# A change to a kernel

A Trainium2 kernel in raw Bass. Each change is traced through the code before it is run; then its result is given, and at the end why.

## The inputs

From the reference program:

~~~python
D_MODEL = 1024
BATCH = 1
SEQ = 512
DEPTH = 2
GRID_W = 64
D_MIX = D_MODEL
ATTN_WIDTH = D_MIX // 2
SSD_WIDTH = D_MIX - ATTN_WIDTH
HEAD_DIM = 64
N_Q_HEADS = ATTN_WIDTH // HEAD_DIM
N_KV_HEADS = 2
KV_WIDTH = N_KV_HEADS * HEAD_DIM
Q_BLOCK = 128
ROPE_THETA = 10000.0
ROPE_AXIS_DIM = HEAD_DIM // 2
SSD_HEAD_DIM = 64
SSD_HEADS = SSD_WIDTH // SSD_HEAD_DIM
SSD_GROUPS = 2
D_STATE = 128
D_CONV = 5
CONV_PAD = D_CONV // 2
CHUNK = 128
CONV_CH = SSD_WIDTH + 2 * SSD_GROUPS * D_STATE
DT_MIN = 0.001
DT_MAX = 0.1
D_IN_PROJ = ATTN_WIDTH + 2 * KV_WIDTH + SSD_WIDTH + CONV_CH + 2 * SSD_HEADS
D_FF = -(-8 * D_MODEL // (3 * 256)) * 256
EPS = 1e-6
CTX_LEN = 256
RMS_EPS = 1e-6
N_MOD = 6
SHORT_W = 3
HY_WIDTH = 512
HY_EMB = 33
HY_FF = 64
HY_FAST = 0.3
HY_SLOW = 1.5
HY_TARGET = 1e-2
HY_SHIFT = 0.05
ML_HEADS = 4
ML_HEAD_DIM = 128
ML_WIDTH = ML_HEADS * ML_HEAD_DIM
ML_CHUNK = 64
IN0_COLS = 3 * HY_WIDTH + 4 * ML_WIDTH + 4 * ML_HEADS
MLA_HEADS = 8
MLA_NOPE = 128
def setup_inputs(seed=0):
    out = dict(first_inputs(seed))
    for name, value in second_inputs(seed + 1).items():
        if name != "x":
            out[name + "_2"] = value
    return out
def setup_inputs(seed=0):
    import zlib
    import numpy as np
    out = dict(_drawn_inputs(seed))
    spreads = {}
    factors = {'q_norm_w': 8.0,
     'k_norm_w': 8.0,
     'conv_b': 3.528,
     'ssd_norm_w': 3.073,
     'norm_ffn_w': 3.036,
     'final_norm_w': 2.734,
     'ctx_2': 2.999,
     'ada_b_0_2': 2.719,
     'norm_mix_0_2': 8.0,
     'norm_ffn_0_2': 31.701,
     'hy_conv_b_2': 8.0,
     'hy_fb1_2': 8.0,
     'hy_fb2_2': 8.0,
     'hy_freq_2': 8.0,
     'ml_norm_g_2': 200.0,
     'ffn_conv_b_0_2': 49.492,
     'ada_b_1_2': 3.098,
     'norm_mix_1_2': 38.583,
     'norm_ffn_1_2': 48.178,
     'mla_q_norm_2': 47.778,
     'mla_kv_norm_2': 59.402,
     'ffn_conv_b_1_2': 64.0,
     'final_norm_2': 24.664,
     'ml_conv_w_2': 8.0,
     'ml_gate_b_2': 3.432}
    for name, (base, spread) in spreads.items():
        noise = np.random.default_rng([zlib.crc32(name.encode()), seed]).standard_normal(out[name].shape)
        drawn = base * np.exp(spread * noise) if base else spread * noise
        out[name] = jnp.asarray(drawn.astype(out[name].dtype))
    for name, factor in factors.items():
        out[name] = (out[name] * factor).astype(out[name].dtype)
    return out
~~~

## The kernel

This version passes the check below. Parts that the changes do not touch are left out, as marked.

~~~python
from contextlib import ExitStack, contextmanager
from itertools import count
import numpy as np
import concourse.bass as bass
from concourse import mybir
F32 = mybir.dt.float32
F32R = mybir.dt.float32r
ALU = mybir.AluOpType
ACT = mybir.ActivationFunctionType
AX = mybir.AxisListType
P = 128
D = 1024
KT = D // P
CTX, SEQ = 256, 512
TOK = CTX + SEQ
LAT = slice(CTX, TOK)
LT = SEQ // P
FF = 2816
FT = FF // P
HALF = FT // 2
# ... lines 21 to 24 left out
SEGS = [(0, CTX), (CTX, SEQ)]
# ... lines 26 to 32 left out
    first = FIRST_SEMAPHORE
# ... lines 34 to 45 left out
class Ring:
    def __init__(self, nc, ctx, tiles):
# ... lines 48 to 51 left out
        self.arrived = [ctx.enter_context(nc.semaphore("weights_arrived_even", num=100)),
                        ctx.enter_context(nc.semaphore("weights_arrived_odd", num=101))]
# ... lines 54 to 76 left out
    def products(self, pe, n, outs, pairs, before=None):
# ... lines 78 to 89 left out
class Modulation:
    def __init__(self, nc, ctx, weights, out, place):
# ... lines 92 to 95 left out
        self.arrived = [ctx.enter_context(nc.semaphore("ada_even", num=105)),
                        ctx.enter_context(nc.semaphore("ada_odd", num=106))]
# ... lines 98 to 100 left out
        self.first = {}
# ... lines 102 to 126 left out
        self.Z, self.w, self.shift, self.n = Z, weights, shift, weights.shape[0]
# ... lines 128 to 167 left out
        self.segs, self.cuts, self.base = segs, cuts, base
        self.total = sum(w for _, w in segs)
        self.at = [sum(w for _, w in segs[:p]) for p in range(len(segs))]
# ... lines 171 to 185 left out
class Line:
    def __init__(self, nc, K, R, place, M=None, mix=()):
        self.nc, self.K, self.R, self.place, self.M = nc, K, R, place, M
        self.mix = dict.fromkeys(mix)
        self.counts = dict.fromkeys(SIGNALS, 0)
        self.first = R.at
        self.tiles = 0
        self.banks = None
    def take(self, name, n):
        base = self.counts[name]
# ... lines 196 to 207 left out
    def buffer(self, name, shape, offset, dtype=F32):
        return self.nc.alloc_sbuf_tensor_at(unique(name), shape, dtype, offset=self.place + offset)
# ... lines 210 to 254 left out
        self.Z, self.segs, self.after = Z, segs, after
# ... lines 256 to 260 left out
        self.before = 0
    def use(self, tiles):
        self.before = tiles
    def sums(self, pe):
        Z, S = self.Z, self.Z.K["squares"][:, self.span]
# ... lines 266 to 273 left out
        Z = self.Z
# ... lines 275 to 278 left out
        Z = self.Z
# ... lines 280 to 283 left out
        Z = self.Z
# ... lines 285 to 293 left out
        Z = self.Z
# ... lines 295 to 321 left out
        self.Z, self.x, self.span, self.H, self.arrived = Z, x, span, H, arrived
# ... lines 323 to 327 left out
        Z, H, S = self.Z, self.H, self.Z.K["squares"]
# ... lines 329 to 340 left out
        Z, H, S = self.Z, self.H, self.Z.K["squares"][:, self.span]
# ... lines 342 to 354 left out
class Residual(Stage):
    def __init__(self, Z, tiles, rhs, x, segs, gate=None, scaled=False, H=None, squares=False, after=None, kept=None,
                 ada=False, twice=None, shifts=None):
        self.shifts = shifts
        self.Z, self.n, self.rhs, self.x, self.segs, self.gate = Z, tiles, rhs, x, segs, gate
        self.scaled, self.H, self.squares, self.after, self.kept, self.ada = scaled, H, squares, after, kept, ada
        self.twice = twice
        self.first, self.t0 = Z.take_tiles(tiles)
# ... lines 363 to 379 left out
    def square(self, act, j):
        out = self.sq[:, j % 2] if j else self.total
        if self.twice:
            act.activation(out[:, 0:TOK], self.x[:, j], ACT.Square)
            return act.activation(out[:, TOK:TOK + SEQ], self.x[:, j, LAT], ACT.Square,
                                  scale=self.twice.weight[:, j:j + 1])
        return act.activation(out, self.x[:, j, self.span], ACT.Square)
    def sync(self, sp):
        Z = self.Z
# ... lines 389 to 395 left out
        Z = self.Z
# ... lines 397 to 406 left out
        Z, H = self.Z, self.H
# ... lines 408 to 422 left out
        Z, H = self.Z, self.H
# ... lines 424 to 448 left out
                    last = dve.tensor_tensor(self.tmp[:, j % 2, a:a + w], ps, Z.K["rstd"][:, a:a + w], ALU.mult)
# ... lines 450 to 466 left out
class Up(Stage):
    def __init__(self, Z, f0, H, hid, norm=None, h_base=None, conv=None, ada=False, rows=None):
        self.rows = rows
        self.Z, self.f0, self.H, self.hid, self.norm, self.h_base, self.conv, self.ada = Z, f0, H, hid, norm, h_base, conv, ada
        self.first, self.t0 = Z.take_tiles(2 * HALF)
# ... lines 472 to 492 left out
        Z = self.Z
# ... lines 494 to 507 left out
        Z = self.Z
# ... lines 509 to 539 left out
    def vector(self, dve):
        Z, K = self.Z, self.Z.K
# ... lines 542 to 554 left out
            dve.tensor_tensor(self.A[:, 0:self.total], Z.slot(t, 0, self.total), K["rstd"][:, LAT],
                              ALU.mult).then_inc(Z.evacuated, 1)
# ... lines 557 to 571 left out
        def convolved(i):
# ... lines 573 to 576 left out
            base = self.H.form.base
            shifts = base + self.total
            scale = lambda p: K["rstd"][:, self.H.tokens[p][0]:self.H.tokens[p][0] + self.H.tokens[p][1]]
# ... lines 580 to 641 left out
class Shifted(Stage):
    def __init__(self, Z, kinds, H, norm, h_base, taps=None, bias=None, held=0, twice=None, keep=None, latents=None):
        self.Z, self.kinds, self.H, self.norm, self.h_base, self.taps, self.bias = Z, kinds, H, norm, h_base, taps, bias
        self.held, self.twice, self.keep, self.latents = held, twice, keep, latents
        self.first, self.t0 = Z.take_tiles(len(kinds))
# ... lines 647 to 662 left out
        Z, H = self.Z, self.H
# ... lines 664 to 681 left out
        Z, H = self.Z, self.H
# ... lines 683 to 718 left out
    def vector(self, dve):
        Z, K, H = self.Z, self.Z.K, self.H
        lo = H.padded[0][0]
        span = H.padded[-1][0] + H.padded[-1][1] - lo
        base = H.form.base
# ... lines 724 to 737 left out
                last = dve.tensor_tensor(self.A[:, j % 2, at:at + w], Z.slot(t, base + H.pieces[p][0], w), K["rstd"][:, a:a + w],
                                         ALU.mult)
# ... lines 740 to 761 left out
        self.Z, self.H, self.shift = Z, H, shift
        self.hi0 = Z.take("turned_on", 2)
        self.at = slice(H.form.total, H.form.total + 2)
# ... lines 765 to 780 left out
        self.Z, self.x, self.weight = Z, x, weight
# ... lines 782 to 785 left out
        self.after = after
# ... lines 787 to 789 left out
        self.before = tiles
# ... lines 791 to 795 left out
        Z = self.Z
# ... lines 797 to 803 left out
        Z = self.Z
# ... lines 805 to 808 left out
        act.activation(self.cols(6, 10), self.cols(6, 10), ACT.Sqrt, scale=1.0 / D,
                       bias=Z.K["eps"]).then_inc(Z.root_ready, 1)
    def invert(self, dve):
        Z = self.Z
# ... lines 813 to 828 left out
        Z = self.Z
# ... lines 830 to 833 left out
        Z = self.Z
# ... lines 835 to 853 left out
        self.Z, self.x, self.kept, self.ready = Z, x, kept, ready
# ... lines 855 to 859 left out
        self.Z = Z
# ... lines 861 to 864 left out
        self.Z, self.x, self.norm, self.weight, self.out = Z, x, norm, weight, out
# ... lines 866 to 883 left out
            dve.scalar_tensor_tensor(x, x, self.weight[:, k:k + 1], self.Z.K["rstd"][:, LAT], ALU.mult,
                                     ALU.mult).then_inc(self.Z.refined, 1)
class Plain(Stage):
    def __init__(self, Z, tiles, rhs, form, high, low, rest=None, paired=None, also=None, after=None, home=None):
        self.also, self.after, self.home = also, after, home
        self.Z, self.n, self.rhs, self.form = Z, tiles, rhs, form
        self.pair, self.rest, self.paired = (high, low), rest, tiles if paired is None else paired
        self.first, self.t0 = Z.take_tiles(tiles)
# ... lines 892 to 898 left out
        Z = self.Z
# ... lines 900 to 904 left out
        Z = self.Z
# ... lines 906 to 916 left out
        Z = self.Z
# ... lines 918 to 932 left out
class Latents:
# ... lines 934 to 937 left out
        self.Z, self.raw, self.kv, self.q = Z, raw, kv, q
        self.kv_gain, self.q_gain = c("mla_kv_norm"), c("mla_q_norm")
        self.squares = [kv_squares[:, n] for n in range(self.KV)] + [q_squares[:, n] for n in range(self.Q)]
        self.rows = Z.K["squares"]
# ... lines 942 to 955 left out
        Z, on = self.Z, self.Z.mix
# ... lines 957 to 973 left out
    def scalar(self, act, j):
        Z, on = self.Z, self.Z.mix
        if j < self.KV + self.Q:
            act.wait_ge(Z.drained, self.out0 + j + 1)
            if j >= self.KV:
                n = j - self.KV
                act.activation(self.q[0][:, n], self.tokens(j), ACT.Copy,
                               scale=self.q_gain[:, n:n + 1]).then_inc(on["q_hi"], 1)
# ... lines 982 to 1000 left out
        Z, on = self.Z, self.Z.mix
# ... lines 1002 to 1026 left out
        self.Z, self.w, self.high, self.low, self.source, self.after = Z, w, high, low, source, after
# ... lines 1028 to 1035 left out
        self.Z, self.weights, self.latents, self.out = Z, weights, latents, out
        self.queries, self.keys, self.stacked, self.keys_hi, self.keys_lo = queries, keys, stacked, keys_hi, keys_lo
        self.turned, self.queries_at, self.keys_at = turned, queries_at, keys_at
        self.t0 = Z.take_slots(6)
# ... lines 1040 to 1044 left out
        Z, on, H = self.Z, self.Z.mix, self.latents.kv
# ... lines 1046 to 1085 left out
        Z, on = self.Z, self.Z.mix
# ... lines 1087 to 1107 left out
def attention(nc, K, heads, keys, scale, score_parts, values, vrows, out, probs_at, turned_at):
# ... lines 1109 to 1111 left out
    with ExitStack() as ctx:
        pr = nc.alloc_sbuf_tensor_at(unique("probs"), [P, 2, keys], F32, offset=probs_at)
        sm = nc.alloc_sbuf_tensor_at(unique("rows"), [P, 2, 4], F32, offset=probs_at + 2 * keys * ROW)
        pt = nc.alloc_sbuf_tensor_at(unique("probs_t"), [P, 2, kt, SEQ], F32, offset=turned_at)
# ... lines 1116 to 1225 left out
        at, n, s = min(due, key=lambda d: d[:2])
# ... lines 1227 to 1232 left out
class FirstMix(Stage):
# ... lines 1234 to 1244 left out
        self.Z, self.c, self.layer, self.H, self.norm, self.h_base = Z, c, layer, H, norm, h_base
        self.first, self.t0 = Z.take_tiles(len(IN_TILES))
# ... lines 1247 to 1249 left out
        at = [0]
        def buf(name, shape, dtype=F32, offset=None):
# ... lines 1252 to 1269 left out
        self.S = buf("states", [P, 2, 3, SEQ])
        self.bt = buf("b_tokens", [P, 2, LT, P])
        self.sc = buf("bc_scores", [P, 2, LT, P])
        self.rows = buf("sum_rows", [P, SEQ], F32R)
        self.probs = buf("probs", [P, 2, SEQ])
        self.pt = buf("probs_t", [P, 2, LT, P])
# ... lines 1276 to 1297 left out
        at[0] = top
# ... lines 1299 to 1338 left out
        Z, on, R = self.Z, self.on, self.Z.R
# ... lines 1340 to 1364 left out
        Z, on, R, c = self.Z, self.on, self.Z.R, self.c
# ... lines 1366 to 1391 left out
    def tiles_vector(self, dve):
        Z, on, R, K = self.Z, self.on, self.Z.R, self.Z.K
        taps = self.c("conv_w", self.layer).rearrange("p (n w) -> p n w", w=5)
        rstd = K["rstd"][:, LAT]
# ... lines 1396 to 1399 left out
        for j, name in enumerate(IN_TILES):
# ... lines 1401 to 1409 left out
            if name == "dt":
                self.wait(dve, "head_sums", 5)
                dve.tensor_tensor(self.sq[0:16], ps[0:16], rstd[0:16], ALU.mult).then_inc(Z.evacuated, 1)
            else:
# ... lines 1414 to 1419 left out
                dve.tensor_tensor(out, ps, rstd, ALU.mult).then_inc(Z.evacuated, 1)
            if j:
                R.rest(dve, n + 2)
            if 0 <= m < 8:
# ... lines 1424 to 1426 left out
                for q in range(1, 5):
                    if q > 1:
                        self.wait(dve, "tap", 3 * m + q - 1)
                    dve.scalar_tensor_tensor(o, self.raw[:, m % 2, q:q + SEQ], taps[:, m, q:q + 1], o, ALU.mult,
                                             ALU.add).then_inc(on["tap"] if q < 4 else on["conv_done"], 1)
                    if q == 2:
                        yield done + 0.8
    def rope_scalar(self, act):
# ... lines 1435 to 1449 left out
        act.activation(self.rc[:, 8:40], pn[:, 8:40], ACT.Sqrt, scale=1.0, bias=K["eps64"]).then_inc(on["q_root"], 1)
        yield 0.6
        self.wait(act, "v_turned", 1)
        act.activation(self.vt[:], self.bank(BANK_OUT).rearrange("p (t c) -> p t c", t=LT),
                       ACT.Copy).then_inc(on["v_copied"], 1)
# ... lines 1455 to 1504 left out
    def rope_vector(self, dve):
# ... lines 1506 to 1531 left out
        for i in range(5):
# ... lines 1533 to 1554 left out
            dve.tensor_tensor(t2, x, t2, ALU.add).then_inc(on["roped"], 1)
# ... lines 1556 to 1578 left out
    def scale(self, n):
# ... lines 1580 to 1637 left out
    def attention_scalar(self, act):
        on = self.on
        def exp(n):
# ... lines 1641 to 1643 left out
            act.activation(self.probs[:, n % 2], self.bank(BANK_SCORES + n % 2), ACT.Exp, bias=self.sm[:, n % 4, 1:2],
                           scale=self.scale(n), accum_out=self.sm[:, n % 4, 2:3]).then_inc(on["exp"], 1)
        def copy(n):
# ... lines 1647 to 1649 left out
            act.activation(self.pt[:, n % 2], self.bank(BANK_TURNED).rearrange("p (t c) -> p t c", t=LT),
                           ACT.Copy).then_inc(on["turned_copied"], 1)
        def high(p):
            m, qt = p // 4, p % 4
            self.wait(act, "out_turned", p + 1)
            act.activation(self.att_hi[:, m, qt * P:(qt + 1) * P],
                           self.bank(BANK_BACK)[:, 0:P],
                           ACT.Copy).then_inc(on["out_hi"], 1)
# ... lines 1658 to 1676 left out
    def attention_vector(self, dve):
        on = self.on
        def top(n):
# ... lines 1680 to 1687 left out
            dve.tensor_scalar(s[:, 1:2], s[:, 0:1], self.scale(n), -1.0, ALU.mult, ALU.mult).then_inc(on["max"], 1)
        def rows(n):
# ... lines 1690 to 1848 left out
    def ssd_scalar(self, act):
# ... lines 1850 to 1853 left out
        act.activation(self.dta[:], self.dta[:], ACT.Exp, scale=-1.0).then_inc(on["dt_log"], 1)
# ... lines 1855 to 1863 left out
        act.activation(self.rows[0:64], self.bank(BANK_AUX)[0:64], ACT.Copy).then_inc(on["rows_hi"], 1)
        for g in range(2):
            yield 20.25 + 0.5 * g
            self.wait(act, "aux_ready", 7 + g)
            act.activation(self.bt[:, g], self.bank(BANK_AUX).rearrange("p (t c) -> p t c", t=LT),
                           ACT.Copy).then_inc(on["aux_free"], 1)
        for g in range(2):
            yield 21.25 + 0.5 * g
            self.wait(act, "aux_ready", 9 + g)
            act.activation(self.sc[:, g], self.bank(BANK_AUX).rearrange("p (t c) -> p t c", t=LT),
                           ACT.Copy).then_inc(on["aux_free"], 1)
        for i in range(2):
            yield 22.25 + 0.5 * i
            self.wait(act, "aux_ready", 11 + i)
            act.activation(self.S[:, i, 2 * i], self.bank(BANK_AUX), ACT.Copy).then_inc(on["aux_free"], 1)
# ... lines 1879 to 1894 left out
    def norm_scalar(self, act):
# ... lines 1896 to 1905 left out
        for n in range(4):
            yield self.tail() + 1.2 + 0.2 * n
            self.wait(act, "finished", n + 1)
            act.activation(self.ssd_hi[:, n], self.conv[:, n], ACT.Copy).then_inc(on["fine_hi"], 1)
    def gate(self, n):
        return max(self.done(18) + 0.9 + 0.1 * n, self.head(2 * n + 2) + 0.65)
    def ssd_vector(self, dve):
# ... lines 1913 to 1944 left out
        for i in range(2, 6):
# ... lines 1946 to 1950 left out
            dve.tensor_tensor(at, at, self.bank(BANK_AUX), ALU.add).then_inc(on["aux_free"], 1)
        def diag(h):
# ... lines 1953 to 1956 left out
            dve.tensor_tensor(self.Dg[:, h % 2], Z.banks[:, 0:2].rearrange("p d (t c) -> p d t c", t=LT),
                              self.mc[:, h % 2], ALU.add).then_inc(on["diag"], 1)
# ... lines 1959 to 1962 left out
        def skip(h):
# ... lines 1964 to 1966 left out
            dve.scalar_tensor_tensor(x, x, c("d_skip", self.layer)[r:r + 64, n:n + 1], self.bank(BANK_AUX)[r:r + 64],
                                     ALU.mult, ALU.add).then_inc(on["skipped"], 1)
# ... lines 1969 to 2001 left out
    def ssd_pool(self, pool):
# ... lines 2003 to 2024 left out
        def masked(h):
# ... lines 2026 to 2028 left out
            pool.tensor_tensor(self.mc[:, h % 2], masks, by, ALU.add).then_inc(on["masked"], 1)
# ... lines 2030 to 2053 left out
class Gates:
# ... lines 2055 to 2076 left out
    def scalar(self, act, j):
        Z, on = self.Z, self.Z.mix
        if j == self.AT + 1:
            act.wait_ge(on["gates_abs"], 1)
            act.activation(self.u, self.u, ACT.Exp, scale=-1.0).then_inc(on["gates_exp"], 1)
            act.wait_ge(on["gates_exp"], 1)
            act.activation(self.u, self.u, ACT.Ln, bias=1.0).then_inc(on["gates_log"], 1)
        if j == self.AT + 8:
            act.wait_ge(on["gate_cols"], 1)
            act.activation(self.emcol, Z.spread_ps[:, 1, 0:384].rearrange("p (t r) -> p t r", t=6), ACT.Exp,
                           scale=-1.0).then_inc(on["gate_cols_copied"], 1)
# ... lines 2088 to 2114 left out
class Cells(Stage):
# ... lines 2116 to 2172 left out
    def sync(self, sp):
# ... lines 2174 to 2180 left out
        sp.wait_ge(on["gate_rows"], 1)
        sp.dma_start(self.bounds, self.gates.M).then_inc(on["bounds_kept"], 16)
        sp.wait_ge(on["bounds_kept"], 16)
        sp.wait_ge(on["gate_cols"], 1)
# ... lines 2185 to 2191 stand in the diff
            spread(n)
        sp.wait_ge(Z.mix["cell_scores"], 4 * self.PER_HEAD)
        for seg in (1, 0):
            sp.dma_start(self.dft[seg][:], self.dram[f"dft{seg}"]).then_inc(Z.mix["hyena_dft"], 16)
# ... lines 2196 to 2262 left out
    def scalar(self, act):
        Z, on, K = self.Z, self.Z.mix, self.Z.K
        Mb, S, Dc = self.Mb, self.S, self.Dc
        def copy_scores(h, tile):
            for n in range(self.PER_HEAD * h, self.PER_HEAD * (h + 1)):
# ... lines 2268 to 2271 left out
                if h:
                    act.wait_ge(on["cell_weights"], 6 * (2 * h - 1) + self.ORDER[1].index(j) + 1)
                a, w = SEGS[seg]
                act.activation(S[:, j, a:a + w], self.bank(self.last - 2)[:, n % 2, 0:w], ACT.Copy,
                               scale=P ** -0.5).then_inc(on["cell_scores_copied"], 1)
        def copy_tokens(i):
            act.wait_ge(on["hyena_turned"], i + 1)
            act.activation(self.tokens_of[i], Z.spread_ps, ACT.Copy).then_inc(on["hyena_copied"], 1)
# ... lines 2280 to 2314 left out
        act.activation(self.sq[:, 3], self.sq[:, 3], ACT.Sqrt, scale=1.0 / P, bias=K["eps"]).then_inc(on["cell_root"], 1)
    def ended(self, h):
        return 1 + 9 * (h + 1)
    def vector(self, dve):
# ... lines 2319 to 2321 left out
        def mask(q):
# ... lines 2323 to 2328 left out
            dve.scalar_tensor_tensor(self.exponents[:, q % 2], Mb[:, n % 2, j * P:(j + 1) * P],
                                     self.gates.acol[:, j, r:r + 1], K["mask_f"] if d == 0 else K["mask_b"],
                                     ALU.add, ALU.add).then_inc(on["cell_masked"], 1)
# ... lines 2332 to 2346 left out
        def mean(h):
            dve.wait_ge(on["cell_squares"], h + 1)
            dve.tensor_reduce(self.sq[:, h], self.X[:, h].rearrange("p (i c) -> p i c", i=6), AX.X,
                              ALU.add).then_inc(on["cell_means"], 1)
# ... lines 2351 to 2398 left out
        normed(2)
        gated(0)
        inverse(2, slice(3, 4))
        normed(3)
# ... lines 2403 to 2408 stand in the diff
    dft = [over("ctx_dft", [P, 2, 2, P], HYENA_DFT), over("dft", [P, 2, 4, 2 * P], HYENA_DFT + 4 * P * ROW)]
    tokens = [over("ctx_g_tokens", [P, 2, SEQ], HYENA_TOKENS + 4 * SEQ * ROW),
              over("g_tokens", [P, 4, SEQ], HYENA_TOKENS)]
    return dft, tokens
def hyena(nc, K, c, hy, dram, mixed, high, low, base, end, early):
    HALVES_OF = [(0, CTX), (CTX, SEQ)]
    ORDER = [(1, 0), (1, 1), (0, 0)]
    with ExitStack() as ctx:
        def over(name, shape, offset):
            return nc.alloc_sbuf_tensor_at(unique(name), shape, F32, offset=offset)
        at = [base + 12 * TOK * ROW]
        def sb(name, shape):
# ... lines 2421 to 2428 stand in the diff
        F, gt = early
        at[0] += 10 * P * 2 * ROW
        fl0 = sb("ctx_filters", [P, 2, 2, SEQ])
        dc_at = at[0]
        dc = [dc0, sb("filter_decay", [P, 4, SEQ])]
        I = [sb("ctx_idft", [P, 2, 1, 2, P])]
        turns_by = sb("bias_diagonals", [P, 4, P])
        assert at[0] <= base + HYENA_TOKENS
# ... lines 2437 to 2450 stand in the diff
        pt = ctx.enter_context(nc.psum_tensor(unique("hyena_ps"), [P, 4, 2, 512], F32))
        with stage(nc, "mlp_in", "decay_in", "inverse_in", "mlp_ready", "mlp_read", "angle_ready",
                   "sine_ready", "even_ready", "odd_ready", "odd_copied", "even_read",
                   "weights_combined", "columns_zero", "columns_ready", "bias_turned", "filters_ready", "shaped", "spectrum", "y_ready", "left", "left_hi", "left_lo", "dve_step") as (
                block, mlp_in, decay_in, inverse_in, mlp_ready, mlp_read, angle_ready,
                sine_ready, even_ready, odd_ready, odd_copied, even_read,
                weights_combined, columns_zero, columns_ready, bias_turned, filters_ready, shaped, spectrum, y_ready, left, left_hi, left_lo, dve_step):
            @block.sync
            def _(sp):
                sp.dma_start(fw[:], dram["filter_w"]).then_inc(mlp_in, 16)
                for seg in (1, 0):
                    sp.dma_start(dc[seg][:], dram[f"decay{seg}"]).then_inc(decay_in, 16)
                for seg in (1, 0):
                    sp.dma_start(I[seg][:], dram[f"idft{seg}"]).then_inc(inverse_in, 16)
                sp.wait_ge(inverse_in, 32)
# ... lines 2466 to 2474 stand in the diff
                    for q in range(2):
                        for s in range(S):
                            mm = pe.matmul(pt[:, slot, q], F[seg][:, q, p * S + s, k * P:(k + 1) * P],
# ... lines 2478 to 2533 stand in the diff
                    for p in range(2):
                        if k == 0:
                            pe.matmul(out[:, p * L2:(p + 1) * L2], turns_by[:, m],
                                      hy[:, 8 + m, a + p:a + p + 2 * L2 - 1:2], start=p == 0 or not seg, stop=False)
# ... lines 2538 to 2542 left out
                short = lambda m: pt[:, 2, m // 2, (m % 2) * CTX:(m % 2 + 1) * CTX]
                pe.wait_ge(bias_turned, 4)
                pe.wait_ge(spectrum, 1)
                pe.wait_ge(odd_copied, 6)
                for m in range(4):
                    mm = back(short(m), 0, m, 0, cg[2])
# ... lines 2549 to 2555 stand in the diff
                for m in range(4):
                    back(long(m), 1, m, 1, cg[1]).then_inc(y_ready, 1)
            LEAVES = [(seg, m) for seg in (0, 1) for m in range(4)]
            def by_parity(x, seg):
                a, L = HALVES_OF[seg]
# ... lines 2561 to 2564 left out
            def _(act):
# ... lines 2566 to 2568 left out
                def odds(n, slot):
                    act.wait_ge(odd_ready, n + 1)
                    if n >= 2:
                        act.wait_ge(even_read, n - 1)
                    act.activation(odd[n % 2], pt[:, slot], ACT.Copy).then_inc(odd_copied, 1)
                sine(0, first[:])
                for m in range(4):
# ... lines 2576 to 2595 stand in the diff
            @block.vector
            def _(dve):
                chain = Chain(dve, dve_step)
                MAGIC, INV = 12582912.0, float(np.float32(1 / (2 * np.pi)))
                HI = 6.28125
                MID = float(np.float32(2 * np.pi - HI))
                LO = float(2 * np.pi - HI - MID)
                def angle(n, slot):
# ... lines 2604 to 2613 stand in the diff
                    for part in (HI, MID, LO):
                        chain.step(dve.scalar_tensor_tensor(u[:], r[:], -part, u[:], ALU.mult, ALU.add))
                    dve.tensor_scalar(u[:], u[:], 3.1415925, -3.1415925, ALU.min, ALU.max).then_inc(angle_ready, 1)
                def combine(n, slot, out):
                    dve.wait_ge(even_ready, n + 1)
                    dve.wait_ge(odd_copied, n + 1)
                    dve.tensor_tensor(out[:, 0], pt[:, slot], odd[n % 2], ALU.add)
                    dve.tensor_tensor(out[:, 1], pt[:, slot], odd[n % 2], ALU.subtract).then_inc(even_read, 1)
                def shape(n, slot, seg, t):
# ... lines 2623 to 2634 stand in the diff
                    dve.tensor_tensor(G[:, 1], ab[:, :, 0, 0], ab[:, :, 1, 0], ALU.subtract).then_inc(spectrum, 1)
                def leave(n, y):
                    seg, m = LEAVES[n]
                    if n >= 2:
# ... lines 2639 to 2645 left out
                                      by_parity(high[:, 4 + m], seg).bitcast(F32), ALU.subtract).then_inc(left_lo, 1)
                dve.memset(last_row[:], 0.0).then_inc(columns_zero, 1)
                angle(0, 0)
                dve.wait_ge(mlp_in, 16)
# ... lines 2650 to 2675 stand in the diff
                    leave(n, pt[:, 3 * (m // 2), m % 2] if seg else pt[:, 2, m // 2, (m % 2) * CTX:(m % 2 + 1) * CTX])
                    if n:
                        rest(n - 1)
                rest(len(LEAVES) - 1)
# ... lines 2680 to 2733 left out
CONSTS = ["ident", "ones", "ones64", "swap", "le", "ge", "gt", "lt", "mask_f", "mask_b"]
# ... lines 2735 to 2789 left out
def feed_forward(Z, nc, X, H, norm, h_base, segs, conv=None, gate=None, H2=None, ada=False, down_ada=False,
                 last=(), twice=None, shifts=None, rows=None):
    hid = pair_at(nc, "hidden", [P, HALF, sum(w for _, w in segs)], Z.place)
# ... lines 2793 to 2802 left out
class Start(Stage):
    def __init__(self, Z, ins, X):
        self.Z, self.ins, self.X = Z, ins, X
    def sync(self, sp):
# ... lines 2807 to 2812 left out
        sp.dma_start(K["consts"], ins["consts"]).then_inc(Z.consts_in, 16)
        sp.dma_start(K["rope"], ins["rope"]).then_inc(Z.rest_in, 16)
        sp.dma_start(X[:, :, 0:CTX], ins["ctx"]).then_inc(Z.rest_in, 16)
# ... lines 2816 to 2863 left out
def build(nc, ins, places, out, stop=None):
    K = {"stop": stop}
    with ExitStack() as ctx:
        def sb(name, shape):
            return ctx.enter_context(nc.sbuf_tensor(name, shape, F32))
# ... lines 2869 to 2886 left out
        def c(name, layer=None):
            a, w = places[name if layer is None else f"{name}{layer}"]
            return V[:, a:a + w]
# ... lines 2890 to 2894 left out
        vec = lambda layer, which, v: (
# ... lines 2896 to 2999 left out
def padded(v):
    out = np.zeros((P,) + v.shape[1:], np.float32)
    out[:v.shape[0]] = v
    return out
def constants():
# ... lines 3005 to 3016 left out
    consts = np.stack([np.asarray(tables[n], np.float32) for n in CONSTS], axis=1)
# ... lines 3018 to 3024 left out
    zs = []
    for seg, (_, L) in enumerate(SEGS):
# ... lines 3027 to 3034 left out
        out[f"decay{seg}"] = np.ascontiguousarray(
            decay.reshape(S, P, 2, 512).transpose(1, 2, 0, 3).reshape(P, 2 * S, 512)).astype(np.float32)
        w = np.pi * (2 * np.arange(L // 2) + 1) / (2 * L)
        waves = np.stack([np.cos(np.outer(pos, w)), np.sin(np.outer(pos, w))])
        out[f"dft{seg}"] = np.ascontiguousarray(
# ... lines 3040 to 3046 stand in the diff
    vec = {}
    on = on_partitions
    feat = lambda x: np.ascontiguousarray(x.reshape(-1, KT, P).transpose(2, 1, 0))
    a["x"], a["ctx"] = feat(i["x"]), feat(i["ctx_2"])
    heads = [0, 4, 1, 5, 2, 6, 3, 7]
    for n in range(2):
# ... lines 3053 to 3063 left out
        for name in ("q_norm_w", "k_norm_w"):
            vec[f"{name}{n}"] = on(np.tile(i[name][n], 2))
        vec[f"dt_bias{n}"] = np.tile(i["dt_bias"][n].reshape(1, 16), (P, 1))
        vec[f"a_log{n}"] = np.tile(i["a_log"][n].reshape(1, 16), (P, 1))
# ... lines 3068 to 3071 left out
        if n == 1:
            rows = up.T.reshape(2, FT, P, D)
# ... lines 3074 to 3088 left out
        gb[row:row + 4, 0] = i["ml_gate_b_2"][4 * kind:4 * kind + 4]
    heads = [w[:, a + P * h:a + P * h + P] for h in range(4) for a in (1536, 2048)]
    a["w_in2"] = tiled(np.concatenate([w[:, :1536], w[:, 3072:3584], g, *heads, w[:, 2560:3072]], axis=1))
    vec["gate_b"] = gb
# ... lines 3093 to 3105 stand in the diff
    a["mla_down"] = tiled(np.concatenate([w[:, 384:640], w[:, :384], w[:, 640:704], w[:, 640:704]], axis=1))
    u = i["mla_w_uq_2"].reshape(384, 8, 192)
    a["mla_uq"] = tiled(np.concatenate([u[:, :, :128].reshape(384, -1), u[:, :, 128:].reshape(384, -1)], axis=1))
    u = i["mla_w_ukv_2"].reshape(256, 8, 256)
    a["mla_uk"] = tiled(np.ascontiguousarray(u[:, :, :128]).reshape(256, -1))
# ... lines 3111 to 3132 left out
~~~

## The check

Each version is built for the chip and then run in the instruction-level simulator with its race detector on. The run must end, and the outputs must be finite and agree with the reference within bounds. A version can fail by a data race, a semaphore race, a deadlock, NaN or inf, wrong values, a read of memory that it has not written, or a refusal by the build. The simulator fills memory that was never written with NaN and refuses most reads of bytes that still belong to an earlier tile. The race detector takes semaphore waits and drains, with what follows from them, as order. Queue order serves between TensorE's matmuls and transposes, except in the row-tile case below; on another engine it does not order a compute instruction's write after an earlier compute instruction's read, whatever the distance. It also counts as data races, when nothing orders them, two engines on one PSUM bank and 32-partition quadrant, reads included; two matmuls from different row tiles of one tiling mode into one bank and quadrant; and two Pool instructions in which different Q7 cores both read or both write the same 16 partitions, the cores being counted from each operand's start partition. A wait on an engine's compute instruction covers its earlier compute instructions. Most reads of SBUF or PSUM bytes last written under another tensor's name are refused, padding included.

## Change 1, to the kernel above

~~~diff
--- before.py
+++ after.py
@@ -2185,7 +2185,7 @@
         for n in range(2):
             spread(n)
         sp.wait_ge(Z.evacuated, self.last + 1)
-        sp.dma_start(Z.K["consts"][0:64, 4], self.dram["filter_w"][:, 0:P]).then_inc(Z.mix["network_in"], 16)
+        sp.dma_start(Z.K["consts"][:, 4], self.dram["filter_w"][:, 0:P]).then_inc(Z.mix["network_in"], 16)
         sp.dma_start(Z.K["rstd"][0:33], self.dram["positions"]).then_inc(Z.mix["network_in"], 16)
         sp.wait_ge(Z.mix["network_in"], 32)
         for n in range(2, 8):
@@ -2403,6 +2403,8 @@
         for h in range(1, 4):
             gated(h)
 HYENA_DFT, HYENA_TOKENS = 49664, 81344
+NETWORK_TILES = [(0, 0, 0), (1, 0, 0), (0, 1, 0), (1, 1, 0), (1, 0, 1), (1, 1, 1)]
+NETWORK_ROWS = [slice(0, 64), slice(64, P)]
 def hyena_early(nc, base):
     def over(name, shape, offset):
         return nc.alloc_sbuf_tensor_at(unique(name), shape, F32, offset=base + offset)
@@ -2421,8 +2423,9 @@
             offset = at[0]
             at[0] += int(np.prod(shape[1:])) * ROW
             return over(name, shape, offset)
-        fw = sb("filter_w", [64, 2 * SEQ + 64 + 64])
-        hid = sb("filter_hidden", [64, TOK])
+        fw = sb("filter_w", [P, 2 * SEQ + 64 + 64])
+        hid = sb("filter_hidden", [P, TOK // 2])
+        at[0] += TOK // 2 * ROW
         last_row = sb("first_hidden_column", [64, 2, P])
         dc0 = sb("ctx_filter_decay", [P, 2, SEQ])
         assert at[0] == base + HYENA_DFT
@@ -2437,14 +2440,15 @@
         at[0] = base + HYENA_TOKENS
         fl = [fl0, sb("filters", [P, 2, 4, SEQ])]
         cf = over("f_combined", [P, 2, 2, SEQ], dc_at)
+        short_f = over("ctx_f_combined", [P, 2, 2, SEQ], base + 4 * TOK * ROW)
         I.append(sb("idft", [P, 2, 2, 2, 2 * P]))
         cg = [sb("g_combined", [P, 2, 2, SEQ]) for _ in ORDER]
         ab_at = at[0]
         ab = sb("products", [P, 2, 2, 2, SEQ])
         assert at[0] <= end
-        u, r, first = (over(name, [64, TOK], ab_at + n * TOK * ROW)
+        u, r, first = (over(name, [P, TOK // 2], ab_at + n * TOK * ROW)
                        for n, name in enumerate(("angle", "turns", "first_hidden")))
-        fwc = over("filter_w_combined", [64, 2, SEQ], ab_at + 4 * TOK * ROW)
+        fwc = over("filter_w_combined", [P, 2, SEQ], base + 4 * TOK * ROW + 4 * SEQ * ROW)
         spare = mixed[:, 0:4].rearrange("p n t -> p (n t)")
         made = [spare[:, (4 + n) * SEQ:(5 + n) * SEQ] for n in range(2)]
         odd = [spare[:, 2 * SEQ * n:2 * SEQ * (n + 1)].rearrange("p (q w) -> p q w", q=2) for n in range(2)]
@@ -2466,9 +2470,10 @@
             @block.tensor
             def _(pe):
                 def mlp(n, slot):
-                    for seg, (a, w) in enumerate(SEGS):
-                        lhs, x = (K["consts"][0:33, 4, 0:64], K["rstd"][0:33, a:a + w]) if n == 0 else (K["consts"][0:64, 4, 64:P], first[:, a:a + w])
-                        mm = pe.matmul(pt[0:64, slot, seg, 0:w], lhs, x, start=True, stop=True)
+                    for rows, cut in zip(NETWORK_ROWS, (slice(0, TOK // 2), slice(TOK // 2, TOK))):
+                        lhs, x = (K["consts"][0:33, 4, 0:64], K["rstd"][0:33, cut]) if n == 0 else (
+                            K["consts"][rows, 4, 64:P], first[rows])
+                        mm = pe.matmul(pt[rows, slot, 0, 0:TOK // 2], lhs, x, start=True, stop=True)
                     mm.then_inc(mlp_ready, 1)
                 def half(slot, p, seg, k, data, ready):
                     S = 1 + seg
@@ -2478,56 +2483,56 @@
                                            data(q, p * S + s), start=s == 0, stop=s == S - 1)
                     mm.then_inc(ready, 1)
                 def filters(slot, seg, p, s):
-                    t0 = HALVES_OF[seg][0] + 2 * P * s + p
+                    n = NETWORK_TILES.index((seg, p, s))
+                    rows = NETWORK_ROWS[n // 3]
                     first_row = p == 0 and s == 0
                     for q in range(2):
-                        mm = pe.matmul(pt[:, slot, q], hid[:, t0:t0 + 2 * P - 1:2], fwc[:, q], start=True,
+                        mm = pe.matmul(pt[:, slot, q], hid[rows, n % 3 * P:(n % 3 + 1) * P], fwc[rows, q], start=True,
                                        stop=not first_row)
                         if first_row:
-                            mm = pe.matmul(pt[:, slot, q], last_row[:, seg], fw[:, 128 + SEQ:128 + 2 * SEQ], start=False,
+                            mm = pe.matmul(pt[:, slot, q], last_row[:, seg], fw[0:64, 128 + SEQ:128 + 2 * SEQ], start=False,
                                            stop=True)
                     mm.then_inc(filters_ready, 1)
                 g = lambda seg: (lambda q, t: gt[seg][:, t])
                 f = lambda seg: (lambda q, t: fl[seg][:, q, t])
                 mlp(0, 0)
                 half(1, 1, 1, 0, g(1), odd_ready)
+                pe.wait_ge(mlp_read, 1)
+                half(0, 0, 1, 0, g(1), even_ready)
                 pe.wait_ge(sine_ready, 1)
                 mlp(1, 2)
-                half(0, 0, 1, 0, g(1), even_ready)
-                half(3, 0, 1, 1, g(1), even_ready)
+                half(3, 0, 0, 0, g(0), even_ready)
+                pe.wait_ge(odd_copied, 1)
+                half(1, 1, 0, 0, g(0), odd_ready)
                 pe.wait_ge(even_read, 1)
                 half(0, 1, 1, 1, g(1), odd_ready)
-                pe.wait_ge(odd_copied, 1)
-                half(1, 0, 0, 0, g(0), even_ready)
                 pe.wait_ge(mlp_read, 2)
-                half(2, 1, 0, 0, g(0), odd_ready)
                 pe.wait_ge(sine_ready, 2)
                 pe.wait_ge(weights_combined, 2)
+                pe.wait_ge(columns_ready, 1)
+                filters(2, 0, 0, 0)
                 pe.wait_ge(even_read, 2)
-                pe.wait_ge(columns_ready, 1)
-                filters(3, 0, 0, 0)
+                filters(3, 0, 1, 0)
                 pe.wait_ge(odd_copied, 2)
-                filters(0, 0, 1, 0)
+                half(1, 0, 1, 1, g(1), even_ready)
+                pe.wait_ge(shaped, 1)
+                half(2, 0, 0, 0, f(0), even_ready)
+                pe.wait_ge(shaped, 2)
+                pe.wait_ge(odd_copied, 3)
+                half(0, 1, 0, 0, f(0), odd_ready)
+                filters(3, 1, 0, 0)
                 pe.wait_ge(even_read, 3)
-                filters(1, 1, 0, 0)
-                pe.wait_ge(odd_copied, 3)
-                filters(2, 1, 0, 1)
-                pe.wait_ge(shaped, 1)
-                filters(3, 1, 1, 0)
-                pe.wait_ge(shaped, 2)
+                filters(1, 1, 0, 1)
+                pe.wait_ge(even_read, 4)
+                filters(2, 1, 1, 0)
+                pe.wait_ge(odd_copied, 4)
                 filters(0, 1, 1, 1)
-                pe.wait_ge(shaped, 3)
-                half(1, 0, 0, 0, f(0), even_ready)
                 pe.wait_ge(shaped, 4)
-                half(2, 1, 0, 0, f(0), odd_ready)
-                pe.wait_ge(shaped, 5)
                 half(3, 0, 1, 0, f(1), even_ready)
                 pe.wait_ge(shaped, 6)
-                half(0, 1, 1, 0, f(1), odd_ready)
-                pe.wait_ge(even_read, 4)
-                half(1, 0, 1, 1, f(1), even_ready)
-                pe.wait_ge(odd_copied, 4)
-                half(2, 1, 1, 1, f(1), odd_ready)
+                half(1, 1, 1, 0, f(1), odd_ready)
+                half(2, 0, 1, 1, f(1), even_ready)
+                half(0, 1, 1, 1, f(1), odd_ready)
                 pe.wait_ge(inverse_in, 32)
                 def back(out, seg, m, k, data):
                     a, L2 = HALVES_OF[seg][0], HALVES_OF[seg][1] // 2
@@ -2549,7 +2554,7 @@
                 mm.then_inc(y_ready, 1)
                 pe.wait_ge(spectrum, 2)
                 pe.wait_ge(even_read, 5)
-                pe.wait_ge(odd_copied, 5)
+                pe.wait_ge(odd_copied, 6)
                 for m in range(4):
                     back(long(m), 1, m, 0, cg[0])
                 pe.wait_ge(spectrum, 3)
@@ -2576,20 +2581,20 @@
                     act.activation(turns_by[:, m], K["ident"], ACT.Copy,
                                    scale=c("hy_bias")[:, m:m + 1]).then_inc(bias_turned, 1)
                 odds(0, 1)
+                odds(1, 1)
                 sine(1, hid[:])
                 act.wait_ge(sine_ready, 2)
                 act.wait_ge(columns_zero, 1)
-                act.activation(last_row[:, 0, 0:1], hid[:, 0:1], ACT.Copy, scale=-1.0)
-                act.activation(last_row[:, 1, 0:1], hid[:, CTX:CTX + 1], ACT.Copy,
+                act.activation(last_row[:, 0, 0:1], hid[0:64, 0:1], ACT.Copy, scale=-1.0)
+                act.activation(last_row[:, 1, 0:1], hid[0:64, P:P + 1], ACT.Copy,
                                scale=-1.0).then_inc(columns_ready, 1)
-                odds(1, 0)
-                odds(2, 2)
+                odds(2, 0)
+                odds(3, 0)
+                odds(4, 1)
                 act.wait_ge(shaped, 6)
                 for m in range(4, 8):
                     act.activation(high[:, m - 4], mixed[:, m], ACT.Copy).then_inc(left_hi, 1)
-                odds(3, 2)
-                odds(4, 0)
-                odds(5, 2)
+                odds(5, 0)
                 for n, (seg, m) in enumerate(LEAVES):
                     act.wait_ge(left, n + 1)
                     act.activation(by_parity(high[:, 4 + m], seg), parts(made[n % 2], seg), ACT.Copy).then_inc(left_hi, 1)
@@ -2604,10 +2609,8 @@
                     dve.wait_ge(mlp_ready, n + 1)
                     if n:
                         dve.wait_ge(sine_ready, n)
-                    for seg, (a, w) in enumerate(SEGS):
-                        last = dve.tensor_scalar(u[:, a:a + w], pt[0:64, slot, seg, 0:w], c("filter_b")[0:64, n:n + 1],
-                                                 c("filter_freq")[0:64, 0:1], ALU.add, ALU.mult)
-                    last.then_inc(mlp_read, 1)
+                    dve.tensor_scalar(u[:], pt[:, slot, 0, 0:TOK // 2], c("filter_b")[:, n:n + 1], c("filter_freq")[:, 0:1],
+                                      ALU.add, ALU.mult).then_inc(mlp_read, 1)
                     dve.wait_ge(mlp_read, n + 1)
                     chain.step(dve.tensor_scalar(r[:], u[:], INV, MAGIC, ALU.mult, ALU.add))
                     chain.step(dve.tensor_scalar(r[:], r[:], MAGIC, None, ALU.subtract))
@@ -2623,12 +2626,14 @@
                     dve.wait_ge(filters_ready, n + 1)
                     dve.tensor_tensor(fl[seg][:, :, t], pt[:, slot], dc[seg][:, t].unsqueeze(1).broadcast_to([P, 2, SEQ]),
                                       ALU.mult).then_inc(shaped, 1)
-                def multiply(n, unit):
+                def multiply(n, unit, cf):
                     G = cg[unit]
                     dve.wait_ge(even_read, 4 + n)
                     dve.tensor_tensor(ab[:, 0], G[:], cf[:], ALU.mult)
                     dve.tensor_tensor(ab[:, 1, :, 0], G[:, :, 1], cf[:, :, 0], ALU.mult)
                     chain.step(dve.tensor_tensor(ab[:, 1, :, 1], G[:, :, 0], cf[:, :, 1], ALU.mult))
+                def add(n, unit):
+                    G = cg[unit]
                     dve.tensor_tensor(ab[:, 0, :, 0], ab[:, 0, :, 0], ab[:, 0, :, 1], ALU.add)
                     chain.step(dve.tensor_tensor(ab[:, 1, :, 0], ab[:, 1, :, 0], ab[:, 1, :, 1], ALU.subtract))
                     dve.tensor_tensor(G[:, 0], ab[:, :, 0, 0], ab[:, :, 1, 0], ALU.add)
@@ -2650,26 +2655,32 @@
                 dve.tensor_tensor(fwc[:, 0], fw[:, 128:128 + SEQ], fw[:, 128 + SEQ:], ALU.add).then_inc(weights_combined, 1)
                 dve.tensor_tensor(fwc[:, 1], fw[:, 128 + SEQ:], fw[:, 128:128 + SEQ],
                                   ALU.subtract).then_inc(weights_combined, 1)
+                combine(0, 0, cg[0])
                 angle(1, 2)
-                combine(0, 0, cg[0])
-                combine(1, 3, cg[1])
-                combine(2, 1, cg[2])
+                combine(1, 3, cg[2])
                 dve.wait_ge(decay_in, 32)
-                for n, (slot, seg, t) in enumerate(((3, 0, 0), (0, 0, 1), (1, 1, 0), (2, 1, 1), (3, 1, 2), (0, 1, 3))):
-                    shape(n, slot, seg, t)
+                shape(0, 2, 0, 0)
+                shape(1, 3, 0, 1)
+                combine(2, 1, cg[1])
+                combine(3, 2, short_f)
+                shape(2, 3, 1, 0)
+                shape(3, 1, 1, 1)
+                multiply(0, 2, short_f)
+                shape(4, 2, 1, 2)
+                shape(5, 0, 1, 3)
+                dve.wait_ge(shaped, 6)
+                add(0, 2)
+                combine(4, 3, cf)
+                multiply(1, 0, cf)
+                add(1, 0)
+                dve.wait_ge(spectrum, 2)
+                combine(5, 2, cf)
+                multiply(2, 1, cf)
+                add(2, 1)
                 for m in range(4):
                     dve.wait_ge(left_hi, m + 1)
                     dve.tensor_tensor(low[1][:, m], mixed[:, 4 + m], high[:, m].bitcast(F32),
                                       ALU.subtract).then_inc(left_lo, 1)
-                dve.wait_ge(shaped, 6)
-                combine(3, 1, cf)
-                multiply(0, 2)
-                dve.wait_ge(spectrum, 1)
-                combine(4, 3, cf)
-                multiply(1, 0)
-                dve.wait_ge(spectrum, 2)
-                combine(5, 1, cf)
-                multiply(2, 1)
                 dve.wait_ge(spectrum, 3)
                 for n, (seg, m) in enumerate(LEAVES):
                     dve.wait_ge(y_ready, n - 2 if seg else 1)
@@ -3040,7 +3051,9 @@
             waves.reshape(2, S, P, 2, L // 2).transpose(2, 0, 3, 1, 4).reshape(P, 2, 2 * S, L // 2)).astype(np.float32)
         out[f"idft{seg}"] = np.ascontiguousarray(
             (waves / L).reshape(2, L // 2, 2, S, P).transpose(4, 0, 3, 2, 1)).astype(np.float32)
-    out["positions"] = np.concatenate(zs, axis=1).astype(np.float32)
+    zs = np.concatenate(zs, axis=1).astype(np.float32)
+    order = [(CTX if seg else 0) + 2 * P * s + p + 2 * i for seg, p, s in NETWORK_TILES for i in range(P)]
+    out["positions"] = np.ascontiguousarray(zs[:, order])
     return out
 def lay_out(i):
     a = constants()
@@ -3093,13 +3106,13 @@
     no_bias = np.zeros(1024, np.float32)
     vec["conv2_w"] = np.concatenate([on(i["hy_conv_w_2"]), on(i["ml_conv_w_2"])], axis=1)
     vec["conv2_b"] = np.concatenate([on(i["hy_conv_b_2"]), on(no_bias)], axis=1)
-    vec["filter_b"] = padded(np.stack([i["hy_fb1_2"], i["hy_fb2_2"]], axis=1))
-    vec["filter_freq"] = padded(i["hy_freq_2"].reshape(64, 1))
+    vec["filter_b"] = np.tile(np.stack([i["hy_fb1_2"], i["hy_fb2_2"]], axis=1), (2, 1))
+    vec["filter_freq"] = np.tile(i["hy_freq_2"].reshape(64, 1), (2, 1))
     vec["hy_bias"] = on(i["hy_bias_2"])
     vec["ml_norm"] = on(i["ml_norm_g_2"])
     fw1 = np.zeros((64, 64), np.float32)
     fw1[:33] = i["hy_fw1_2"]
-    a["filter_w"] = np.concatenate([fw1, i["hy_fw2_2"], i["hy_fw3_2"]], axis=1)
+    a["filter_w"] = np.tile(np.concatenate([fw1, i["hy_fw2_2"], i["hy_fw3_2"]], axis=1), (2, 1))
     a["w_out20"] = tiled(i["w_out_0_2"])
     a["w_out21"] = tiled(i["mla_w_o_2"])
     w = i["mla_w_down_2"]
~~~

### Trace

1. Hunks in order.
- `Cells.sync`: the DMA into `consts[...,4]` grows from 64 to 128 partitions.
- New `NETWORK_TILES` and `NETWORK_ROWS`. `fw` and `hid` become 128-partition buffers, and `hid` is 384 columns.
- `short_f` is new and `fwc` moves, both to `base + 4*TOK*ROW` and up. `u`, `r`, `first` become [P, 384].
- PE: `mlp` and `filters` use row tiles 0 and 64, and the order or slots of most `half`/`filters` calls change. The wait before `long` becomes `odd_copied` 6.
- ACT: `odds` slots and positions change, and `last_row` sources change.
- DVE: `angle` reads PSUM in one instruction. `multiply` splits into `multiply` and `add`, and the combine/shape order changes.
- Host: `positions` is permuted; `filter_w`, `filter_b`, `filter_freq` are duplicated.

2. Layout of the network. Tile n has columns `n % 3 * P` in rows `n // 3`. `mlp(0)` puts position columns 0:384 in PSUM rows 0:64 and 384:768 in rows 64:128. The host order lists (seg, p, s) at `CTX*seg + 256*s + p + 2*i`, which matches the old `t0` with step 2. Checks: n=0 starts at 0, n=1 at 256 and n=5 at 256+256+1=513. `last_row` takes columns 0 and P, the first positions of tiles 0 and 1. The two `first_row` tiles are n=0 and n=1, both in rows 0:64, where `last_row` and `fw[0:64]` live. Values agree.

3. Do two row tiles meet in one bank and quadrant? In `mlp(1, 2)`, row tile 0 writes partitions 0:64 and row tile 64 writes 64:128 of one bank, which are different quadrants. `filters` uses row tile 0 for n=0,2,1 (slots 2,3,3) and row tile 64 for n=4,3,5 (slots 1,2,0). Slot 2 sees n=0 and then n=3, separated by `shaped` 1 and `even_read` 4. Closed.

4. Space. `fw` is 4608 bytes, `hid` plus its filler 3072, `last_row` 1024 and `dc0` 4096, starting at 36864. The sum is 49664, equal to `HYENA_DFT`. `short_f` is 8192 bytes and `fwc` 4096; from 4*768*4=12288 they end at 24576 = 8*768*4, the place of tiles 4 to 7 in a 12-tile buffer at `base`. Printed PE lines read only `hy[:, 8 + m]`; whether unprinted lines still read tiles 4 to 7 is not shown.

5. Does `fl[1]` overwrite tokens still needed? It starts at `HYENA_TOKENS`, over both token buffers. The first write there is `shape(2, 3, 1, 0)`, which waits `filters_ready` 3. The last token reader, `half(1, 0, 1, 1, g(1), even_ready)`, precedes `filters(3, 1, 0, 0)` on PE. A wait on that filter covers it. Closed.

6. PE sequence with counts.
- `mlp(0,0)`; odd 1 in slot 1; after `mlp_read` 1, even 1 in slot 0.
- `mlp(1,2)`; even 2 in slot 3; after `odd_copied` 1, odd 2 in slot 1; after `even_read` 1, odd 3 in slot 0.
- Filters 1 in slot 2; after `even_read` 2, filters 2 in slot 3; after `odd_copied` 2, even 3 in slot 1.
- After `shaped` 1, even 4 in slot 2; after `shaped` 2 and `odd_copied` 3, odd 4 in slot 0 and filters 3 in slot 3.
- After `even_read` 3, filters 4 in slot 1; after `even_read` 4, filters 5 in slot 2; after `odd_copied` 4, filters 6 in slot 0.
- After `shaped` 4, even 5 in slot 3; after `shaped` 6, odd 5 in slot 1, even 6 in slot 2, odd 6 in slot 0.
Each reuse up to here has a wait on the previous reader of its slot. The ACT slots 1,1,0,0,1,0 and the DVE combine slots 0,3,1,2,3,2 match.

7. Is there a cycle? DVE `combine(3, 2, short_f)` needs `even_ready` 4 and `odd_copied` 4. ACT `odds(3, 0)` needs odd 4 and `even_read` 2, and odd 4 needs `shaped` 2, which DVE has given. `odds(4, 1)` stands before ACT's wait for `shaped` 6; odd 5 itself follows `shaped` 6, which DVE reaches without `odds(4)`. `combine(4, 3, cf)` then finds `odd_copied` 5. `odds(5, 0)` needs odd 6 and `even_read` 4. No cycle in the printed lines.

8. DVE hazards. The removed `dve.wait_ge(spectrum, 1)` ordered the `ab` reads of the first product before the next `ab` writes. In its place `multiply(1, 0, cf)` waits `even_read` 5, signalled by `combine(4, 3, cf)`, issued after `add(0, 2)`; a wait on an engine's compute instruction covers its earlier compute instructions. `combine(5, 2, cf)` follows `spectrum` 2, so the reads of `cf` by `multiply(1)` are done. `cf` lies over the decay table, and its first write now comes after `shaped` 6. Closed.

9. The inverse phase. `short = lambda m: pt[:, 2, m // 2, ...]` targets slot 2, both banks. Before the change slot 2 held odd 6, and the wait `pe.wait_ge(odd_copied, 6)` covered its reader. Now slot 2 holds even 6, from `half(2, 0, 1, 1, f(1), even_ready)`, whose reader is `combine(5, 2, cf)` on DVE, signalling `even_read` 6. What holds PE before `back(short(m), 0, m, 0, cg[2])`? The printed waits are `inverse_in` 32, `bias_turned` 4, `spectrum` 1 and `odd_copied` 6.

10. Test each for an implied order after `combine(5)`. `spectrum` 1 comes from `add(0, 2)`, which precedes `combine(4)`, `multiply(1)`, `add(1)`, the wait for `spectrum` 2 and only then `combine(5, 2, cf)`. `odd_copied` 6 comes from `odds(5, 0)`, which needs PE's odd 6 and `even_read` 4, from `combine(3)`. `inverse_in` comes from DMA and `bias_turned` from early ACT copies. None follows `combine(5)`. The later `even_read` 5 and `spectrum` 2 waits guard `long` only, and stand after the short matmuls. Lines 2538 to 2542 finish `back` and lead to `short`; no printed line there waits for `even_read` 6.

11. So PE may write slot 2 while, or before, DVE reads even 6 from the same two banks and all quadrants. The wait that moved to `odd_copied` 6 for `long` is right for slot 0 but leaves slot 2 uncovered. The Trainium skill's PSUM page says engines on one bank and quadrant need a semaphore, and hardware does not arbitrate. Values would be damaged as well, since DVE has a long chain left after `spectrum` 1.

12. Remaining place: the `consts` DMA adds partitions 64:128 of index 4 (`le`). The left-out readers cannot be settled, though any full-height use after it was already broken by the old overwrite of rows 0:64. `filter_w` has 128 rows, so the DMA shapes match.

13. Ranking: the slot 2 conflict between `back(short(m), ...)` and `combine(5, 2, cf)` has no ordering on any schedule and is met before the outputs. Possible unseen readers of tiles 4 to 7 are only a question. The forecast is a data race in PSUM.

Verdict before the run: it fails with a data race (chance of passing: 4 in 100).

### Result

The version failed with a data race.

~~~text
PsumBankConflict: PSUM bank conflict (core 0): DVE READ(hyena_ps_158) and the earlier PE WRITE(hyena_ps_158) both use PSUM bank 4, partitions 0-31, and nothing orders them: the earlier instruction is PE instruction #7502 and engine DVE is only synchronized with PE instructions through #7490.
Prior Instruction I-15598 :  PE Matmult out=[dt.float32@hyena_ps_158_set+2432:[[4096, 128], [1, 128]]] in=[dt.float32@ctx_idft_144_15480_set+384:[[512, 128], [1, 128]], dt.float32@g_combined_152_15488_set+1664:[[2048, 128], [1, 128]]] start_tensor_calc=False stop_tensor_calc=True tile_size=(128, 128) tile_position=(0, 0) 
Current Instruction I-15798 : DVE TensorTensor wait:S[odd_copied]>=6 out=[dt.float32@f_combined_147_15483_set:[[2048, 128], [1, 1024]]] in=[dt.float32@hyena_ps_158_set+2048:[[4096, 128], [1, 1024]], dt.float32@x_set+1024:[[6144, 128], [1, 1024]]] op=AluOpType.add 
~~~

## Trying a fix

Steps 9 to 11 found it: the PE Matmult at offset 2432 is `back(short(1), ...)`, slot 2, bank 4; the DVE read from 2048 is `combine(5, 2, cf)`. PE is instruction #7502, DVE knows #7490. The short matmuls need `even_read` 6.

~~~diff
--- before.py
+++ after.py
@@ -2549,5 +2549,5 @@
                 pe.wait_ge(bias_turned, 4)
                 pe.wait_ge(spectrum, 1)
-                pe.wait_ge(odd_copied, 6)
+                pe.wait_ge(even_read, 6)
                 for m in range(4):
                     mm = back(short(m), 0, m, 0, cg[2])
~~~

The sixth `combine` signals `even_read` 6 after reading both banks of slot 2 and after waiting for `odd_copied` 6, so the replaced wait is implied. It needs only `spectrum` 2 and halves issued earlier on PE, so no cycle arises. The long matmuls keep their waits for slots 0 and 3. The remaining risk is a fault hidden behind this one: an unprinted reader of tiles 4 to 7 or of the widened `consts` entry, or a value error. Chance of passing: 85 in 100.

The patched version passed the check.

The pass confirms that `even_read` 6 ends the conflict, and the check reported no second fault behind it; the version was not run on a chip. The patch cures the fault and keeps the whole change, but the short inverse can no longer overlap DVE work before `combine(5, 2, cf)`. Moving `short` and the matching read in `leave` to slot 1, whose last reader `odds(4, 1)` is covered by `odd_copied` 6, is another possible repair; it was not run. The forecast's "needs only `spectrum` 2" omits the wait for `odd_copied` 6. ACT's `odds(5, 0)` gives it after `shaped` 6, odd 6 and `even_read` 4, none of which needs the short matmuls, so there is still no cycle.

## Why change 1 failed

The rule comes from the check and the Trainium skill's PSUM page: two engines on one PSUM bank and 32-partition quadrant must be ordered. Before the change slot 2 held the last odd half, read by ACT's `odds(5, 2)`, so the wait for `odd_copied` 6 covered it. On a chip the results could be wrong too: the skill reports measured collisions for such pairs, and a `start=True` matmul could also overwrite the half before DVE reads it.

The trace in hindsight. The trace's verdict was right. Steps 9 to 11 decided it: they name the slot, its reader and each printed wait that fails to follow that reader.

The slot lists in step 6, the 49664 and 24576 byte sums in step 4 and the tile orders in step 3 recount correctly.

Step 4's doubt about unseen readers of tiles 4 to 7 and step 12's about unseen readers of `consts` rested on left-out lines. The patched version keeps both changes, so the check's pass settles them for the simulator. Step 10 also leaned on the left-out end of `back`; the reported conflict bears its reading out.

To carry over. When a change reassigns PSUM slots, find for each later matmul group the last reader of its slot in the new assignment, and check that the group's waits follow that reader, since an unchanged wait may name the engine that read the slot before.
